# A change to a kernel

A Trainium2 kernel in Tile. Each change is traced through the code before it is run; then its result is given, and at the end why.

## The inputs

From the reference program:

~~~python
D_MODEL = 1024
BATCH = 1
SEQ = 256
DEPTH = 2
PLE_DIM = 256
BLOCK_Q = 128
DIFF_HEADS = 4
DIFF_DK = 64
DIFF_DV = 2 * DIFF_DK
RET_HEADS = 4
RET_DK = 64
RET_DV = 128
RET_CHUNK = 128
FOX_HEADS = 16
FOX_DH = D_MODEL // FOX_HEADS
REL_BUCKETS = 32
REL_MAX_DIST = 128
N_GROUPS = 4
EXPERTS_PER_GROUP = 4
N_EXPERTS = N_GROUPS * EXPERTS_PER_GROUP
TOP_K = 2
D_FF_EXPERT = D_MODEL // 2
DEEPNORM_ALPHA = (2 * DEPTH) ** 0.25
DEEPNORM_BETA = (8 * DEPTH) ** -0.25
LN_EPS = 1e-5
ROPE_BASE = 10000.0
A_QK = DIFF_HEADS * 2 * DIFF_DK
A_V = DIFF_HEADS * DIFF_DV
B_QK = RET_HEADS * RET_DK
B_V = RET_HEADS * RET_DV
EVEN_IN = 2 * A_QK + A_V + 2 * B_QK + 2 * B_V
EVEN_OUT = A_V + B_V
ODD_IN = 3 * FOX_HEADS * FOX_DH + FOX_HEADS
kernel_name = "hybrid_diffattn_retnet_fox_groupmoe"
~~~

The reference program's inputs, by name, type and shape:

~~~text
x: float32 [1, 256, 1024]
p: float32 [2, 1, 256, 256]
rel_bias: float32 [32, 4]
router_w: float32 [1024, 16]
even_w_in: float32 [1, 1024, 3072]
even_w_out: float32 [1, 1024, 1024]
even_lambda: float32 [1, 4, 64]
even_diff_norm: float32 [1, 128]
even_ret_norm: float32 [1, 128]
odd_w_in: float32 [1, 1024, 3088]
odd_b_forget: float32 [1, 16]
odd_w_out: float32 [1, 1024, 1024]
ln_mix_g: float32 [2, 1024]
ln_mix_b: float32 [2, 1024]
ln_ffn_g: float32 [2, 1024]
ln_ffn_b: float32 [2, 1024]
moe_w_gate: float32 [2, 16, 1024, 512]
moe_w_up: float32 [2, 16, 1024, 512]
moe_w_down: float32 [2, 16, 512, 1024]
ple_proj: float32 [2, 256, 1024]
ple_gate: float32 [2, 1024, 1024]
~~~

## The kernel

This version passes the check below. Parts that the changes do not touch are left out, as marked.

~~~python
import math
from contextlib import ExitStack
import numpy as np
import concourse.bass as bass
import concourse.tile as tile
from concourse import mybir
from concourse._compat import with_exitstack
F32 = mybir.dt.float32
FR = mybir.dt.float32r
BF = mybir.dt.bfloat16
F16 = mybir.dt.float16
I32 = mybir.dt.int32
U32 = mybir.dt.uint32
AF = mybir.ActivationFunctionType
OP = mybir.AluOpType
AX = mybir.AxisListType
XSLOT = (0, 1, 4), (3, 0, 4)
D = 1024
S = 256
FF = 512
NE = 16
CAP = 64
ALPHA = 4.0 ** 0.25
EPS = 1e-5
UP = 1024.0
LAM_INIT = 0.8 - 0.6 * math.exp(-0.3 * 0)
NEG = -1e30
DEPTH = 2
NBUF = 18
CUT = 2
NSPL = 4
PPAT = 5
FIXED, LIGHT = 6, 32
UNITS = [(0, 1), (2, 3), (4, 5), (6, 7), (8, 9), (12, 13, 14, 15), (10, 11)]
LAST = len(UNITS) - 1
PLACES = {20: "split", 21: "split", **{j + i: n for j in (14, 37, 58) for i, n in enumerate((0, 1, "late"))}, 79: 0, 22: 2}
EARLY = [("pg", DEPTH - 1, 0, 0), ("pg", DEPTH - 1, 0, 1), ("pg", DEPTH - 1, 1, 0)]
def moe_steps(l):
    def down(p, fh=(0, 1)):
        return [("d", l, e, h) for h in fh for e in UNITS[p]]
    out = []
# ... lines 42 to 61 left out
            def qk(g):
                return [("oqk", g, kh) for kh in range(2)]
            def v(h):
                return [("ov", h, kh) for kh in range(2)]
# ... lines 66 to 70 left out
PLAN = plan()
NCHUNK = len(PLAN)
def stored():
    moe = [(n, l, e, h) for l in range(DEPTH) for e in range(NE) for n in "gud" for h in range(2)]
    return moe + [k for k in PLAN if k not in set(moe)]
STORED = stored()
AT = {k: i for i, k in enumerate(STORED)}
PLACE = {}
# ... lines 79 to 85 left out
    def kn(w, k0, c0, nk=4, nc=512):
        return w[k0 * 128:(k0 + nk) * 128, c0:c0 + nc].reshape(nk, 128, nc).transpose(1, 0, 2)
# ... lines 88 to 108 left out
    def __init__(self, parts):
        self.n = 8 // len(parts)
        self.parts = [t.rearrange("p (k t) -> p k t", k=self.n) for t in parts]
    def __getitem__(self, at):
        p, k, t = at
        i = (k.start if isinstance(k, slice) else k) // self.n
        k = slice(k.start - i * self.n, k.stop - i * self.n) if isinstance(k, slice) else k - i * self.n
        return self.parts[i][p, k, t]
def t5_buckets():
    d = np.maximum(np.arange(256), 1).astype(np.float32)
    large = 16 + (np.log(d / np.float32(16)) / np.float32(math.log(8)) * np.float32(16)).astype(np.int32)
    large = np.minimum(large, 31)
    dist = np.arange(256)
    return np.where(dist < 16, dist, large)
C_ID, C_ONE, C_STR, C_CT, C_ST, C_J, C_STAY = 0, 128, 256, 384, 512, 640, 768
# ... lines 124 to 154 left out
P_MG, P_MB, P_FG, P_FB, P_DG, P_RG, P_BF, P_RW, P_WF, P_END = 0, 16, 32, 48, 64, 65, 66, 67, 323, 579
def params(inp):
    p = np.zeros((128, P_END), np.float32)
    def col(a):
        return a.reshape(2, 8, 128).transpose(2, 0, 1).reshape(128, 16)
# ... lines 160 to 172 left out
def trunk(ctx: ExitStack, tc, w, xT_d, pT_d, prm_d, rows_d, rb_d, cst_d, e_d, dt_d, out):
    nc = tc.nc
    PE, ACT, DVE, POOL = nc.tensor, nc.scalar, nc.vector, nc.gpsimd
    const = ctx.enter_context(tc.tile_pool(name="const", bufs=1))
    big = ctx.enter_context(tc.tile_pool(name="big", bufs=1))
    wp = ctx.enter_context(tc.tile_pool(name="wp", bufs=NBUF * CUT))
    wsp = ctx.enter_context(tc.tile_pool(name="wsp", bufs=NSPL))
    small = ctx.enter_context(tc.tile_pool(name="small", bufs=2))
    psum = ctx.enter_context(tc.tile_pool(name="psum", bufs=4, space=bass.MemoryType.PSUM))
    dram = ctx.enter_context(tc.tile_pool(name="dram", bufs=1, space=bass.MemoryType.DRAM))
    def bank(tag, dt=F32):
        return psum.tile([128, 512], dt, name=tag, tag=tag)
    ahead = {}
    pos = [0]
    def room(n=4):
        return [wp.tile([128, 2048 // CUT], F32, name="wt", tag="wt") for _ in range(n * CUT // 4)]
    def quarters(t):
        return [x[:, j:j + 512] for x in t for j in range(0, x.shape[-1], 512)]
    ranked = {}
    def source(key, c):
        if key[0] in ("g", "u", "d") and key[2] >= FIXED:
            l = key[1]
            of = w[(l * NE + FIXED) * 6:(l + 1) * NE * 6].rearrange("(x j) p c -> x j p c", j=6)
            if callable(ranked[l]):
                ranked[l] = ranked[l]()
            return of[bass.ds(ranked[l][key[2] - FIXED], 1), "gud".index(key[0]) * 2 + key[3], :, c]
        return w[AT[key], :, c]
    def fetch(n=1):
        for _ in range(n):
            i = pos[0]
            if i >= NCHUNK:
                return
            place = PLACE.get(i)
            if place == "split":
                t = [wsp.tile([128, 512], F32, name="wt", tag=g) for g in ("whi", "wlo") for _ in range(2)]
            elif place is None:
                t = room(2 if PLAN[i][0] == "pp" else 4)
            elif place == "late":
                t = [late[0].tile([128, 2048], F32, name="wt", tag="late")]
            else:
                t = [slot(XSLOT[PLAN[i][1]][place], "wt", shape=(128, 2048))]
            c = 0
            for part in t:
                n = part.shape[-1]
                m = 512 if PLAN[i][0] == "d" and PLAN[i][2] in UNITS[LAST] and PLAN[i][3] else n
                for j in range(0, n, m):
                    nc.sync.dma_start(out=part[:, j:j + m], in_=source(PLAN[i], slice(c + j, c + j + m)))
                c += n
            t = quarters(t)
            ahead[PLAN[i]] = t
            pos[0] += 1
    def take(key, drop=True):
        while key not in ahead:
            fetch()
        return ahead.pop(key) if drop else ahead[key]
    late = [None]
    stay = const.tile([128, C_END - C_STAY], F32, name="stay")
    prm = const.tile([128, P_END], F32, name="prm")
    def slot(i, name, dt=F32, shape=(128, 8, S)):
        return big.tile(list(shape), dt, name=name, tag=f"s{i}")
# ... lines 233 to 237 left out
    rb = const.tile([33, 4], F32, name="rb")
    scr = dram.tile([4, 384], F32, name="scr")
# ... lines 240 to 253 left out
    mhalf = const.tile([128, 8], F32, name="mhalf")
    DVE.memset(mhalf, -0.5)
    warm = const.tile([128, 1], F32, name="warm")
    def preload(after=None):
        with tc.issue_after(after.ins) if after else ExitStack():
            ACT.activation(warm, mhalf[:, 0:1], AF.Exp)
    preload()
    def staying(c, n):
        return stay[:, c - C_STAY:c - C_STAY + n]
    slots, i16, w4, sumr = staying(C_SL, 64), staying(C_I16, 16), staying(C_W4, 4), staying(C_R, 96)
    rw = prm[:, P_RW:P_RW + 256].rearrange("p (k e) -> p k e", k=8)
    wf = prm[:, P_WF:P_WF + 256].rearrange("p (k e) -> p k e", k=8)
    identr = const.tile([128, 128], FR, name="identr")
    ident = identr.bitcast(F32)
    sob = const.tile([128, 256], BF, name="sob")
    onesb, strictb = sob[:, 0:128], sob[:, 128:256]
    rc = const.tile([128, 16], F32, name="rc")
    def centred(l):
        t = wsp.tile([128, 512], F32, name="rt", tag="wlo")
# ... lines 273 to 283 left out
    def rsqrt(out_, in_):
        return POOL.tensor_tensor(out_, in_, mhalf[:, 0:in_.shape[-1]], op=OP.pow)
    def split(hi, lo, src, after=None, eng=None, first=None):
        with tc.issue_after(first.ins) if first else ExitStack():
            i = ACT.activation(hi, src, AF.Copy)
        with tc.issue_after(after.ins) if after else ExitStack():
            return i, (eng or DVE).tensor_tensor(lo, src, hi, op=OP.subtract)
    parted, held = {}, []
    def part(key, j, *how):
        if (key, j) not in parted:
            if held and not how:
                how = held.pop(0)
            parted[key, j] = wsplit(take(key, drop=j == 3)[j], *how)
        return parted[key, j]
    def prepare(keys, n=NSPL):
        for i in range(n):
            part(keys[i // 4], i % 4)
    def early(keys, after):
        for key in keys:
            for j in range(4):
                t = wp.tile([128, 2048 // CUT], FR, name="wf", tag="wt")
                hi, lo = t[:, 0:512], t[:, 512:1024]
                after = split(hi, lo, take(key, drop=j == 3)[j], after[1], None, after[0])
                parted[key, j] = hi, lo
        return after
    def wsplit(src, *how):
        hi = wsp.tile([128, 512], FR, name="whi", tag="whi")
        lo = wsp.tile([128, 512], FR, name="wlo", tag="wlo")
        split(hi, lo, src, *how)
        return hi, lo
    def mm3(o, wa, wb, start, stop):
        for i, (p, q) in enumerate(((0, 0), (1, 0), (0, 1))):
            PE.matmul(o, lhsT=wa[p], rhs=wb[q], start=start and i == 0, stop=stop and i == 2, skip_group_check=True)
    def halves(o):
        return [o[:, 0:256], o[:, 256:512]]
    def proj_T(outs, keys, x2, nblk, then={}, first=(0, 2)):
        ws = {}
        for k in range(8):
            ws[k] = part(keys[k // 4], k % 4)
            steps = [(k, b, i) for j in ((0, 1), (2,)) for b in range(nblk) for i in j] if k < 6 else \
                [(kk, b, i) for b in range(nblk) for kk in (6, 7) for i in range(3)] if k == 7 else []
            for kk, b, i in steps:
                m = PE.matmul(outs[b], lhsT=ws[kk][i % 2][:, b * 128:(b + 1) * 128], rhs=x2[i // 2][:, kk, :],
                              start=kk == 0 and b in first and i == 0, stop=kk == 7 and i == 2, skip_group_check=True)
            if k in then:
                then[k]()
        return m
    def proj_tok(banks, keys, x2, then={}):
        for k in range(8):
            w2 = part(keys[k // 4], k % 4)
            for tt in range(2):
                mm3(banks[tt], [t[:, k, tt * 128:(tt + 1) * 128] for t in x2], w2, k == 0, k == 7)
            if k in then:
                then[k]()
    def layer_norm_T(acc, dst, g0, b0, two, n2=None, residual=None, parts=None, copies=None, parting=None):
        st = [small.tile([128, 2, 6], F32, name="lnst") for _ in range(2)]
        pw = []
        m2 = small.tile([128, 2, 2], F32, name="lnmv", bufs=1)
        v2, r2, nm = [small.tile([128, 2], F32, name=n, bufs=1) for n in ("lnve", "lnrs", "lnnm")]
        def bn(tt, nh):
            DVE.bn_stats(st[tt][:, nh, :], acc[tt][nh])
        def stats(tt):
            tt = slice(tt, tt + 1) if tt is not None else slice(0, 2)
            for i in range(tt.start, tt.stop):
                DVE.bn_aggr(m2[:, i, :], st[i])
            i = DVE.tensor_scalar(v2[:, tt], m2[:, tt, 1], EPS / ALPHA ** 2, 1.0 if parts else UP ** -2, op0=OP.add,
                                  op1=OP.mult)
            pw.append(rsqrt(r2[:, tt], v2[:, tt]))
            return i
        def shift(tt):
            DVE.tensor_scalar(nm[:, tt:tt + 1], m2[:, tt, 0:1], r2[:, tt:tt + 1], -1.0, op0=OP.mult, op1=OP.mult)
        def scaled(tt, nh, o, eng):
            if eng is ACT:
                return ACT.activation(o, acc[tt][nh], AF.Identity, bias=nm[:, tt:tt + 1], scale=r2[:, tt:tt + 1])
            return DVE.tensor_scalar(o, acc[tt][nh], m2[:, tt, 0:1], r2[:, tt:tt + 1], op0=OP.subtract, op1=OP.mult)
        def own(tt):
            return [two.tile([128, 512], F32, name="tok", tag=("a", "aT", "sT", "sT")[2 * tt + nh], bufs=1 + tt)
                    for nh in range(2)]
        def scale(tt, tok, engs):
            shift(tt)
            for nh in range(2):
                scaled(tt, nh, tok[nh], engs[nh])
            return tok
        def transposed(src, j):
            pt = bank("w").rearrange("p (b t) -> p b t", b=4)
            for b in range(4):
                PE.transpose(pt[:, b, :], src[j][:, b * 128:(b + 1) * 128], ident)
            return pt
        def turn(tt, tok, j, eng):
            c = slice(tt * 128, (tt + 1) * 128)
            pt = transposed(tok, j)
            for b in range(4):
                k = 4 * j + b
                g, be = prm[:, g0 + k:g0 + k + 1], prm[:, b0 + k:b0 + k + 1]
                if eng is DVE:
                    DVE.tensor_scalar(dst[:, k, c], pt[:, b, :], g, be, op0=OP.mult, op1=OP.add)
                else:
                    ACT.activation(dst[:, k, c], pt[:, b, :], AF.Identity, bias=be, scale=g)
        def turn_parts(tok):
# ... lines 383 to 389 left out
            def evac(k, o):
                g, be = prm[:, g0 + k:g0 + k + 1], prm[:, b0 + k:b0 + k + 1]
                if o is ACT:
                    return ACT.activation((dst if k else parts[0])[:, k, :], pts[k], AF.Identity, bias=be, scale=g)
                return DVE.tensor_scalar(dst[:, k, :], pts[k], g, be, op0=OP.mult, op1=OP.add)
            def low(k, o):
                return o.tensor_tensor(parts[1][:, k, :], dst[:, k, :], parts[0][:, k, :], op=OP.subtract)
# ... lines 397 to 399 left out
            for ks in ((1,), (2, 3), (4, 5), (6, 7)):
                for k in ks:
                    with tc.issue_after(a.ins):
                        a = evac(k, ACT)
                k2 = slice(ks[0], ks[-1] + 1)
                with tc.issue_after(i.ins):
                    i = DVE.tensor_copy(parts[0][:, k2, :], dst[:, k2, :])
                j = low(k2, DVE if ks[0] < 4 else POOL)
# ... lines 408 to 413 left out
        if parts:
            for tt, nh in ((0, 0), (1, 0), (0, 1)):
                bn(tt, nh)
            with tc.issue_after(stats(0).ins):
                bn(1, 1)
            i = stats(1)
            with tc.issue_after(i.ins):
                shift(0)
                DVE.tensor_scalar(*copies[0], 0.5, None, op0=OP.mult)
            toks = [own(tt) for tt in range(2)]
            for nh in range(2):
                for tt, eng in enumerate((ACT, DVE)):
                    i = scaled(tt, nh, toks[tt][nh], eng)
            with tc.issue_after(i.ins):
                DVE.tensor_scalar(*copies[1], 0.5, None, op0=OP.mult)
            for j in range(3):
# ... lines 430 to 435 left out
        z = [two.tile([128, 512], F32, name="tok", tag="sT") for _ in range(2)]
# ... lines 437 to 453 left out
        def upper(tt, tok, nh, after):
            with tc.issue_after(after.ins):
                ACT.activation(n2[0][:, tt, nh * 512:(nh + 1) * 512], tok[nh], AF.Copy)
        def lower(tt, tok, nh, eng):
            c = slice(nh * 512, (nh + 1) * 512)
            return eng.tensor_tensor(n2[1][:, tt, c], tok[nh], n2[0][:, tt, c], op=OP.subtract)
# ... lines 460 to 463 left out
        def finish(after):
            for nh in range(2):
                upper(1, z, nh, after)
            for j in range(2):
                turn(1, z, j, ACT)
            def rest(behind):
                for nh in range(2):
                    with tc.issue_after(behind):
                        i = lower(1, z, nh, DVE)
                return i.ins
            return rest
        return lt, r2[:, 1:2], finish
    def logits_T(w32, xs, tiles=((0, S),)):
        o = bank("w")
        for t0, t1 in tiles:
            for k in range(8):
                for i, x in enumerate(xs):
                    j = k % 4
                    PE.matmul(o[32 * j:32 * j + 32, t0:t1], lhsT=w32[:, k, :], rhs=x[:, k, t0:t1],
                              start=t0 == 0 and k < 4 and i == 0, stop=k > 3 and i == len(xs) - 1,
                              tile_position=(0, 32 * j), skip_group_check=True)
        t = wsp.tile([128, 512], F32, name="lgT", tag="whi")[:, 0:256]
        return t, DVE.tensor_copy(t, o[:, 0:256])
    def even(x2, y2, acc):
        with ExitStack() as es:
            one = es.enter_context(tc.tile_pool(name="ev1", bufs=1))
            two = es.enter_context(tc.tile_pool(name="ev2", bufs=2))
            dt = one.tile([128, 4, 256], F32, name="dt")
            qka = slot(4, "qka")
            qaT, kaT = qka[:, 0:4, :], qka[:, 4:8, :]
            def heads_T(dst, c0, scale):
                keys = [("ein", c0, kh) for kh in range(2)]
                bk = [bank("acc") for _ in range(2)]
                proj_T([o for t in bk for o in halves(t)], keys, x2, 4)
                for i in range(2):
                    ACT.activation(dst[:, 2 * i:2 * i + 2, :].rearrange("p b t -> p (b t)"), bk[i], AF.Copy,
                                   scale=scale)
# ... lines 501 to 519 left out
            def a_scores(h):
                t = two.tile([128, 2, 384], F32, name="t")
# ... lines 522 to 530 left out
                nm = two.tile([128, 2, 2], F32, name="nm")
                DVE.tensor_reduce(nm[:, 1, :], t[:, :, 0:256], axis=AX.X, op=OP.max, negate=True)
                DVE.tensor_reduce(nm[:, 0, :], t[:, :, 256:384], axis=AX.X, op=OP.max, negate=True)
                rs = two.tile([128, 2, 2], F32, name="rs")
# ... lines 535 to 538 left out
                ri = two.tile([128, 2, 2], F32, name="ri", bufs=4)
                DVE.reciprocal(ri, rs)
                co = two.tile([128, 2], F32, name="co")
# ... lines 542 to 553 left out
            def tok(c0, then={}):
                keys = [("ein", c0, kh) for kh in range(2)]
                bk = [bank("acc") for _ in range(2)]
                proj_tok(bk, keys, x2, then)
                return bk
# ... lines 559 to 561 left out
            lsum = one.tile([128, 2], F32, name="lsum")
            lscr = two.tile([128, 2, 384], F32, name="t")[:, 0, 0:64]
# ... lines 564 to 567 left out
            lexp = one.tile([128, 2], F32, name="lexp")
            ACT.activation(lexp, lsum, AF.Exp)
            nlam = one.tile([128, 1], F32, name="nlam")
            DVE.tensor_tensor(nlam, lexp[:, 1:2], lexp[:, 0:1], op=OP.subtract)
            DVE.tensor_scalar(nlam, nlam, LAM_INIT, None, op0=OP.subtract)
            bias = one.tile([128, 4, 384], F32, name="bias")
# ... lines 574 to 613 left out
            sT = one.tile([128, 4, 384], F32, name="sT", tag="bias")
# ... lines 615 to 625 left out
            def pv(src, v, tt, h, o):
                q = slice(h * 128, (h + 1) * 128)
                PE.matmul(o[:, q], lhsT=src[tt], rhs=v[:, 0, q], start=True, stop=tt == 0)
                if tt:
                    PE.matmul(o[:, q], lhsT=src[2], rhs=v[:, 1, q], start=False, stop=True)
            yh, yl = slot(2, "yh", FR), slot(4, "yl", FR)
            y2.extend((yh, yl))
            gs = one.tile([128, 2], F32, name="gs")
            DVE.tensor_scalar(gs[:, 0:1], prm[:, P_DG:P_DG + 1], (1.0 - LAM_INIT) / ALPHA, None, op0=OP.mult)
            DVE.tensor_scalar(gs[:, 1:2], prm[:, P_RG:P_RG + 1], 1.0 / ALPHA, None, op0=OP.mult)
            def to_yT(src, k0, g, tt):
                pt = bank("w").rearrange("p (b t) -> p b t", b=4)
                for h in range(4):
                    PE.transpose(pt[:, h, :], src[:, h * 128:(h + 1) * 128], ident)
                c = slice(tt * 128, (tt + 1) * 128)
                i = ACT.activation(yh[:, k0:k0 + 4, c], pt, AF.Copy, scale=g)
                DVE.scalar_tensor_tensor(yl[:, k0:k0 + 4, c], pt, g, yh[:, k0:k0 + 4, c],
                                         op0=OP.mult, op1=OP.subtract)
                return i
            def a_val(tt):
# ... lines 646 to 648 left out
                ms = two.tile([128, 4], F32, name="ms")
                y = two.tile([128, 512], F32, name="ya", tag="t")
                for h in range(4):
                    ACT.activation(y[:, 0:128], o[:, h * 128:(h + 1) * 128], AF.Square, accum_out=ms[:, h:h + 1])
                ra = two.tile([128, 4], F32, name="ra")
                for h in range(4):
                    DVE.tensor_copy(ra[:, h:h + 1], apT[h][1][:, tt, 0:1])
                v = two.tile([128, 4], F32, name="v")
# ... lines 657 to 659 left out
                sc = two.tile([128, 4], F32, name="sc")
# ... lines 661 to 666 left out
            def b_val(tt):
# ... lines 668 to 670 left out
                st = two.tile([128, 4, 6], F32, name="bst")
                mv = two.tile([128, 4, 2], F32, name="bmv")
# ... lines 673 to 676 left out
                v = two.tile([128, 4], F32, name="bv")
                DVE.tensor_scalar(v, mv[:, :, 1], EPS, None, op0=OP.add)
                sc = two.tile([128, 4], F32, name="bsc")
                rsqrt(sc, v)
                y = two.tile([128, 512], F32, name="ya", tag="t")
# ... lines 682 to 686 left out
            ya = [a_val(tt) for tt in range(2)]
            def between(tt):
                to_yT(ya[tt], 0, gs[:, 0:1], tt)
                b_val(tt)
            gb = tok(2560, {5: lambda: between(0), 6: lambda: between(1)})
            for tt in range(2):
                ACT.activation(sg[:, tt, :], gb[tt], AF.Silu)
            x = whole(x2, (POOL, 0, 2), (POOL, 2, 4), (POOL, 4, 6), (POOL, 6, 8))
            for tt in range(2):
                DVE.tensor_tensor(yb[tt], yb[tt], sg[:, tt, :], op=OP.mult)
            out_proj(0, x, y2, acc, 0, 0)
            for tt in range(2):
                i = to_yT(yb[tt], 4, gs[:, 1:2], tt)
            preload(i)
            out_proj(0, x, y2, acc, 0, 1)
            for nh in range(2):
                out_proj(0, x, y2, acc, 1, nh)
    def whole(x2, *pieces):
        x = Blocks(room())
        for eng, k0, k1 in pieces:
            eng.tensor_tensor(x[:, k0:k1, :], *[t[:, k0:k1, :].bitcast(F32) for t in x2], op=OP.add)
        return x
    def out_proj(l, x, y2, acc, kh, nh, k0=0, k1=4):
        if not acc:
            for tt in range(2):
# ... lines 712 to 718 left out
        for kk in range(k0, k1):
            ws[kk] = part(("wo", l, kh, nh), kk)
            order = [(kk, tt) for tt in range(2)] if not (kh and nh) else \
                [(q, tt) for tt in range(2) for q in range(4)] if kk == 3 else []
            for q, tt in order:
                k = 4 * kh + q
                mm3(acc[tt][nh], [t[:, k, tt * 128:(tt + 1) * 128] for t in y2], ws[q], False, k == 7)
    def odd(x2, x, y2, acc):
        with ExitStack() as es:
            one = es.enter_context(tc.tile_pool(name="od1", bufs=1))
            two = es.enter_context(tc.tile_pool(name="od2", bufs=2))
            mask = one.tile([128, 256], BF, name="mask")
            POOL.memset(mask[:, 0:128], 0.0)
            DVE.tensor_scalar(mask[:, 128:256], strictb, -NEG, None, op0=OP.mult)
            sel = one.tile([96, 16], BF, name="sel")
# ... lines 734 to 736 left out
            def forget():
                pz = bank("w")
                PE.matmul(pz[0:96, 0:256], lhsT=sumr, rhs=zt.pop(), start=True, stop=True)
                bf = prm[0:96, P_BF:P_BF + 1]
                az, mz = [two.tile([128, 384], F32, name="z", tag="p", bufs=4)[0:96, 0:256] for _ in range(2)]
# ... lines 742 to 748 left out
                part = two.tile([128, 384], BF, name="z", tag="p", bufs=4)[0:96, 0:256]
# ... lines 750 to 754 left out
            cum3 = one.tile([96, 256], BF, name="cum3")
            v_sb = {}
            vv = slot(1, "vv", shape=(128, 4, 512))
            yh, yl = slot(2, "yh", FR), slot(4, "yl", FR)
            y2.extend((yh, yl))
            def values(vh):
                keys = [("ov", vh, kh) for kh in range(2)]
                bk = [bank("acc") for _ in range(2)]
                proj_tok(bk, keys, x2)
                v_sb[vh] = vv[:, 2 * vh:2 * vh + 2, :]
                for tt in range(2):
                    ACT.activation(v_sb[vh][:, tt, :], bk[tt], AF.Copy)
            def qk_proj(g, then={}):
                keys = [("oqk", g, kh) for kh in range(2)]
                bk = [bank("acc") for _ in range(2)]
                m = proj_T([o for t in bk for o in halves(t)], keys, x2, 4, then)
                q = two.tile([128, 2, 256], F32, name="qT")
                k = two.tile([128, 2, 256], F32, name="kT")
                ACT.activation(q.rearrange("p b t -> p (b t)"), bk[0], AF.Copy, scale=-0.125)
                ACT.activation(k.rearrange("p b t -> p (b t)"), bk[1], AF.Copy)
                return q, k, m
            def scores(g, b, q, k):
# ... lines 777 to 783 left out
                for i in range(2):
# ... lines 785 to 790 left out
                    nm = two.tile([128, 2], F32, name="nm", bufs=4)
                    p = two.tile([128, 384], F32, name="p", bufs=4)
# ... lines 793 to 795 left out
                    rs = two.tile([128, 2], F32, name="rs", bufs=4)
# ... lines 797 to 799 left out
                    ri = two.tile([128, 2], F32, name="ri", bufs=4)
# ... lines 801 to 805 left out
            def turn(ps):
                for i in range(2):
                    pt = bank("w")
                    p = ps[i]
                    PE.transpose(pt[:, 0:128], p[:, 256:384], ident)
                    PE.transpose(pt[:, 128:256], p[:, 0:128], ident)
                    PE.transpose(pt[:, 256:384], p[:, 128:256], ident)
                    if i:
                        ACT.activation(p, pt[:, 0:384], AF.Copy)
                    else:
                        DVE.tensor_copy(p, pt[:, 0:384])
# ... lines 817 to 830 left out
            def s1(i):
                pr[i] = scores(i // 2, i % 2, *qk[i // 2][:2])
            def t(i):
                turn(pr[i])
            def s2(i):
                values_T(i // 2, i % 2, pr.pop(i))
            def qk_next(g):
                prepare([("oqk", g, kh) for kh in range(2)])
            def v_next(vh):
                prepare([("ov", vh, kh) for kh in range(2)])
            def o_next(kh, nh):
                prepare([("wo", 1, kh, nh)])
            def o(kh, nh, k0, k1):
                out_proj(1, x, y2, acc, kh, nh, k0, k1)
            qk[0] = qk_proj(0, {6: lambda: zt.append(logits_T(wf, [x])[0])})
            v_next(0)
            with tc.issue_after(qk[0][2].ins):
                forget()
            values(0)
            qk_next(1)
            qk[1] = qk_proj(1, {1: lambda: s1(0)})
            v_next(1)
            t(0), s1(1), s2(0)
# ... lines 854 to 874 left out
    def router(l, lt, rstd, finish, keep, residual, two):
# ... lines 876 to 879 left out
        def new(shape, name, dt=F32):
            return small.tile([128] + shape, dt, name=name, bufs=1)
# ... lines 882 to 886 left out
        for tt, t in ((0, lg[:, 0, :]), (1, lq)):
            DVE.tensor_reduce(nm[:, tt:tt + 1], t, axis=AX.X, op=OP.max, negate=True)
            i = ACT.activation(ex[:, tt, :], t, AF.Exp, bias=nm[:, tt:tt + 1], accum_out=rs[:, tt:tt + 1])
        with tc.issue_after(lm.ins):
            residual(3, 8)
        rest = finish(i)
# ... lines 893 to 921 left out
        M = keep.tile([128, 2, 16], BF, name="r_M")
# ... lines 923 to 927 left out
        pm = PE.matmul(pv[:, 1, :], lhsT=strictb, rhs=M[:, 1, :], start=False, stop=True)
        with tc.issue_after(pm.ins):
            residual(12, 16)
        pos = keep.tile([128, 2, 16], F32, name="r_pos")
# ... lines 932 to 935 left out
        NS = NE - FIXED
        tmp = two.tile([128, 512], F32, name="r_tmp", tag="a", bufs=1)
# ... lines 938 to 942 left out
        rank = keep.tile([128, 16], U32, name="r_rank")
        spos = keep.tile([128, 2, 16], F32, name="r_spos")
        def arranged(out, in_):
            DVE.tensor_tensor(prod, perm[:, None].to_broadcast([128, 2, NS, NS]),
                              in_[:, :, None, FIXED:].to_broadcast([128, 2, NS, NS]), op=OP.mult)
            DVE.tensor_reduce(out[:, :, FIXED:], prod, axis=AX.X, op=OP.add)
        def order(behind):
            with tc.issue_after(behind):
                DVE.tensor_copy(load, cnt)
                DVE.scalar_tensor_tensor(key[:, 0, 0:NS], load[:, FIXED:], 16.0, i16[:, 0:NS], op0=OP.mult, op1=OP.subtract)
            DVE.tensor_scalar(key[:, 1, 0:NS], key[:, 0, 0:NS], -1.0, None, op0=OP.mult)
            for i in range(2):
                DVE.max(out=far[:, i, :], in_=key[:, i, 0:NS])
                DVE.max_index(out=rank[:, i * (NS - 4):i * (NS - 4) + 8], in_max=far[:, i, :], in_values=key[:, i, 0:NS])
            ranked[l] = lambda: nc.values_load_multi_w_load_instructions(
                rank[0:1, 0:NS], engines=[mybir.EngineType.SP], min_val=0, max_val=NS - 1,
                skip_runtime_bounds_check_because="indices of the largest of so many")[1]
            DVE.tensor_tensor(perm, i16[:, None, 0:NS].to_broadcast([128, NS, NS]),
                              rank[:, 0:NS, None].to_broadcast([128, NS, NS]), op=OP.is_equal)
            DVE.tensor_copy(spos[:, :, 0:FIXED], pos[:, :, 0:FIXED])
            arranged(spos, pos)
        def later():
# ... lines 965 to 974 left out
            gate = keep.tile([128, 2, 16], F32, name="r_gate")
            DVE.tensor_tensor(gate, eq[:, :, 0, :], eq[:, :, 1, :], op=OP.add)
            sgate = keep.tile([128, 2, 16], F32, name="r_sgate")
# ... lines 978 to 983 left out
            fm = small.tile([1, 16], F32, name="r_fm")
            DVE.tensor_tensor(fm, load[0:1], cap[0:1], op=OP.is_gt)
            fi = keep.tile([1, 1], I32, name="r_fi")
# ... lines 987 to 992 left out
    def moe(l, hT, n2, acc, keep, two, xs, residual, *lt):
# ... lines 994 to 998 left out
            def gather(q):
                sl[q] = two.tile([128, 2, 8 * CAP], F16, name="sel", tag="a" if q else "aT", bufs=1)[:, :, 0:4 * CAP]
                xg[q] = slot(xs, "xg")
                return select(q, sl[q])
            def together(q):
                us = UNITS[2 * q:2 * q + 2]
                return [us[0] + us[1]] if len(us) == 2 and us[1] == (us[0][-1] + 1, us[0][-1] + 2) else us
            def select(q, sel):
                c = 0
                for es in together(q):
                    n, p = len(es), pos if q == 0 else spos
                    s = LIGHT if es in UNITS and n == 4 else CAP
                    for tt in range(2):
                        i = DVE.tensor_tensor(sel[:, tt, c:c + n * s].rearrange("p (e s) -> p e s", e=n),
                                              slots[:, None, 0:s].to_broadcast([128, n, s]),
                                              p[:, tt, es[0]:es[0] + n, None].to_broadcast([128, n, s]), op=OP.is_equal)
                    c += n * s
                return i
            def rows(q, kbs):
                xt, sel = xg[q], sl[q]
                n = 128 * len(UNITS[2 * q:2 * q + 2])
                os = {kb: bank("w").rearrange("p (b s) -> p b s", b=2)[:, :, 0:n] for kb in kbs}
                for tj in ((0, 1, 2), (3,)):
                    for kb, b, i in [(kb, b, i) for kb in kbs for b in range(2) for i in tj]:
                        tt, j, k = i // 2, i % 2, 2 * kb + b
                        PE.matmul(os[kb][:, b, :], lhsT=n2[j][:, tt, k * 128:(k + 1) * 128], rhs=sel[:, tt, 0:n],
                                  start=b == 0 and i == 0, stop=i == 3, skip_group_check=True)
                for kb in kbs:
                    o = os[kb]
                    for b in range(2):
                        k = 2 * kb + b
                        g, be = prm[:, g0 + k:g0 + k + 1], prm[:, b0 + k:b0 + k + 1]
                        if kb % 2:
                            DVE.tensor_scalar(xt[:, k, 0:n], o[:, b, :], g, be, op0=OP.mult, op1=OP.add)
                        else:
                            ACT.activation(xt[:, k, 0:n], o[:, b, :], AF.Identity, bias=be, scale=g)
            def back(q, after=None):
                nonlocal og, sgate, fi
                if q == 0:
                    with tc.issue_after(after):
                        og, sgate, fi = later()
                s32 = two.tile([128, 2, 4 * CAP], F32, name="sel", tag="a", bufs=1)
                select(q, s32)
                o = bank("w").rearrange("p (b t) -> p b t", b=2)
                sg = bank("w")
                us = UNITS[2 * q:2 * q + 2]
                for b in range(len(us)):
                    for tt in range(2):
                        c = slice(b * 128, (b + 1) * 128)
                        PE.transpose(o[:, b, tt * 128:(tt + 1) * 128], s32[:, tt, c], ident)
                        PE.matmul(sg[:, 16 * b:16 * b + 16], lhsT=s32[:, tt, c], rhs=sgate[:, tt, :],
                                  start=tt == 0, stop=tt == 1, skip_group_check=True)
                st = two.tile([128, 2, 256], FR, name="sT")
                DVE.tensor_copy(st[:, 0:len(us)], o[:, 0:len(us)])
                sT[q] = st
                gg = two.tile([128, 2], F32, name="gg")
                if len(together(q)) < len(us):
                    for i in range(2):
                        r, c = slice(64 * i, 64 * i + 64), us[0][i]
                        DVE.tensor_scalar(gg[r], sg[r, c:c + 19:18], 1.0 / ALPHA, None, op0=OP.mult)
                else:
                    for b, es in enumerate(us):
                        n = 128 // len(es)
                        for i, e in enumerate(es):
                            r = slice(n * i, n * i + n)
                            DVE.tensor_scalar(gg[r, b:b + 1], sg[r, 16 * b + e:16 * b + e + 1], 1.0 / ALPHA, None, op0=OP.mult)
                gsl[q] = gg
            def gate_up(p, between, amid=None):
                ps = {}
                for n in ("g", "u"):
                    if n == "u" and between:
                        between()
                    ps[n] = o = bank("w")
                    ws = {}
                    for kh in range(2):
                        for i, e in enumerate(UNITS[p]):
                            ws[i, kh] = take((n, l, e, kh))
                    for k in range(8):
                        if n == "g" and k == 4 and amid:
                            amid()
                        for i in range(len(UNITS[p])):
                            m = 128 // len(UNITS[p])
                            c = (p % 2) * 128 + m * i
                            PE.matmul(o[m * i:m * i + m, :], lhsT=xg[p // 2][:, k, c:c + m],
                                      rhs=ws[i, k // 4][k % 4], start=k == 0, stop=k == 7)
                return ps
            def act(ps):
                a = two.tile([128, FF], F32, name="a", bufs=1)
                ACT.activation(a, ps["g"], AF.Silu)
                DVE.tensor_tensor(a, a, ps["u"], op=OP.mult)
                return a
            def act_T(p, a):
                pt = bank("w")
                for f in range(4):
                    PE.transpose(pt[:, f * 128:(f + 1) * 128], a[:, f * 128:(f + 1) * 128], ident)
                t = two.tile([128, 4, 128], F32, name="aT", bufs=1)
                DVE.tensor_copy(t.rearrange("p f s -> p (f s)"), pt)
                aT[p] = t
            def down(p):
                ws = {}
                for fh in range(2):
                    for i, e in enumerate(UNITS[p]):
                        ws[i, fh] = take(("d", l, e, fh))
                ob = [bank("w") for _ in range(2)]
                steps = [(f, nh, i) for f in range(4) for nh in range(2) for i in range(len(UNITS[p]))]
                m = 128 // len(UNITS[p])
                if p == LAST:
                    steps.sort(key=lambda s: (s[0] // 2, s[2]))
                for f, nh, i in steps:
                            PE.matmul(ob[nh][m * i:m * i + m, :], lhsT=aT[p][:, f, m * i:m * i + m],
                                      rhs=ws[i, f // 2][2 * (f % 2) + nh],
                                      start=f == 0, stop=f == 3)
                y2 = []
                gg = gsl[p // 2][:, p % 2:p % 2 + 1]
                for nh in range(2):
                    yh, yl = [wsp.tile([128, 512], FR, name=n, tag=n) for n in ("whi", "wlo")]
                    with ExitStack() as es:
                        if last:
                            for i in last:
                                es.enter_context(tc.issue_after(i.ins))
                        last[:] = (ACT.activation(yh, ob[nh], AF.Copy, scale=gg),
                                   DVE.scalar_tensor_tensor(yl, ob[nh], gg, yh, op0=OP.mult, op1=OP.subtract))
                    y2.append((yh, yl))
                return y2
            def scatter(p, y2):
                for nh in range(2):
                    for tt in range(2):
                        for i in range(2):
                            j = PE.matmul(acc[tt][nh], lhsT=sT[p // 2][:, p % 2, tt * 128:(tt + 1) * 128],
                                          rhs=y2[nh][i], start=False,
                                          stop=p == LAST and i == 1, skip_group_check=True)
                return j
            def overflow():
                T = two.tile
# ... lines 1133 to 1135 left out
                for j in range(4):
                    o = bank("w").rearrange("p (b t) -> p b t", b=2)
                    hT.append(wsp.tile([128, 2, S], F32, name="ohT", tag="wlo"))
# ... lines 1139 to 1148 left out
                with tc.For_i(0, 4 * NE) as it:
# ... lines 1150 to 1152 left out
                    for j in range(4):
                        gu[j] = wsp.tile([128, 4, 128], F32, name="ow", tag="whi")
# ... lines 1155 to 1162 left out
                    for i in range(2):
                        for k in range(8):
                            PE.matmul(o[:, i * S:(i + 1) * S], lhsT=gu[2 * i + k // 4][:, k % 4, :], rhs=hT[k // 2][:, k % 2, :],
                                      start=i == 0 and k == 0, stop=k == 7, skip_group_check=True)
                    at = T([128, S], F32, name="oa", tag="a", bufs=1)
                    ACT.activation(at, o[:, 0:S], AF.Silu)
                    DVE.tensor_tensor(at, at, o[:, S:2 * S], op=OP.mult)
                    DVE.tensor_tensor(at, at, ob[:, 0:S], op=OP.mult)
                    for nh in range(2):
                        wt = wsp.tile([128, 512], F32, name="ow", tag="whi")
# ... lines 1173 to 1176 left out
            def pp(half, pT, ppT):
                wpp = take(("pp", l, half))
                out = []
                if l == DEPTH - 1:
                    for tt in range(2):
                        pb = bank("w")
                        for k in range(2):
                            PE.matmul(pb, lhsT=pT[:, k, tt * 128:(tt + 1) * 128], rhs=wpp[k], start=k == 0, stop=k == 1)
                        out.append((ppT.rearrange("p (t h q) s -> p t h (q s)", t=2, h=2)[:, tt, half, :], pb))
                    return out
                for kb in (2 * half, 2 * half + 1):
                    pb = bank("w").rearrange("p (b t) -> p b t", b=2)
                    for b in range(2):
                        for k in range(2):
                            c = (2 * kb + b) % 4 * 128
                            PE.matmul(pb[:, b, :], lhsT=wpp[k][:, c:c + 128], rhs=pT[:, k, :],
                                      start=k == 0, stop=k == 1, skip_group_check=True)
                    out.append((ppT[:, 2 * kb:2 * kb + 2, :], pb))
                return out
            def broadcast():
                gb = slot(XSLOT[l][0], "gb", shape=(128, 2, 2, 512))
                for j, p in enumerate((P_FG, P_FB)):
                    for nh in range(2):
                        o = bank("w")
                        for b in range(4):
                            c = p + 8 * l + 4 * nh + b
                            PE.transpose(o[:, b * 128:(b + 1) * 128], prm[:, c:c + 1].to_broadcast([128, 128]), ident)
                        ACT.activation(gb[:, j, nh, :], o, AF.Copy)
                return gb
            gb = None
            chosen = gather(0)
            behind = rest(chosen.ins)
            rows(0, (0, 1))
            order(behind)
            for p in range(len(UNITS)):
                ps = gate_up(p, (lambda: act_T(0, a)) if p == 1 else
                             None if p % 2 else lambda: back(p // 2, chosen.ins),
                             None if p else lambda: rows(0, (2, 3)))
                a = act(ps)
                if p:
                    y2 = down(p - 1)
                    act_T(p, a)
                    scatter(p - 1, y2)
                if p == LAST and l == DEPTH - 1:
                    last[:] = early(EARLY, last)
                if p % 2 and p < LAST:
                    gather(p // 2 + 1)
                    rows(p // 2 + 1, (0, 1))
                    rows(p // 2 + 1, (2, 3))
                if p == 4:
                    fetch(11)
                    rv = nc.values_load(fi, min_val=0, max_val=1)
                    with tc.If(rv > 0):
                        overflow()
                if p == 5 and l + 1 < DEPTH:
                    centred(l + 1)
                if p == 5 and l == DEPTH - 1:
                    gb = broadcast()
                if p == PPAT:
                    pT = slot(XSLOT[l][1], "pT", shape=(128, 2, S))
                    nc.gpsimd.dma_start(out=pT, in_=pT_d[l])
                    ppT = keep.tile([128, 8, S], F32, name="ppT", tag="late")
                    for o in pp(0, pT, ppT):
                        DVE.tensor_scalar(*o, 0.5, None, op0=OP.mult)
            with tc.issue_after(scatter(LAST, down(LAST)).ins):
                return ppT, pp(1, pT, ppT), gb
    def ple(l, h2T, h22, ppT):
        x2 = slot(3, "xh", FR), slot(0, "xl", FR)
        x0 = Blocks(room())
        def gates(nh):
            keys = [("pg", l, nh, kh) for kh in range(2)]
            gb = [bank("acc") for _ in range(2)]
            proj_T([o for t in gb for o in halves(t)], keys, h22, 4)
            return gb
        def mix(g, nh, b):
            blk = slice(4 * nh + b, 4 * nh + b + 2)
            x = x0[:, blk, :]
            ACT.activation(x, g.rearrange("p (b t) -> p b t", b=2), AF.Tanh, scale=0.5)
            DVE.scalar_tensor_tensor(x, x, 1.0, ppT[:, blk, :], op0=OP.add, op1=OP.mult)
            DVE.tensor_tensor(x, x, h2T[:, blk, :], op=OP.add)
            split(*[t[:, blk, :] for t in x2], x)
        for nh, key in ((0, ("pg", l, 1, 0)), (1, ("oqk", 0, 0))):
            gb = gates(nh)
            prepare([key])
            for i, g in enumerate(gb):
                mix(g, nh, 2 * i)
        return x2, x0
    def ple_out(l, toks, after, h22, pp, gb):
# ... lines 1265 to 1267 left out
        def at(ts, tt, nh):
            c = 2 * tt + nh
            m = ts[0].shape[-1] // 512
            return ts[c // m][:, c % m * 512:(c % m + 1) * 512]
        for nh in range(2):
            for tt in range(2):
                o = at(h, tt, nh)
                with tc.issue_after(after.ins):
                    POOL.tensor_tensor(o, toks[tt][nh], gb[:, 0, nh, :], op=OP.mult)
                POOL.tensor_tensor(o, o, gb[:, 1, nh, :], op=OP.add)
        def mix(g, tt, nh, c, eng=DVE):
            x = at(xs, tt, nh)[:, c]
            ACT.activation(x, g, AF.Tanh, scale=0.5)
            DVE.scalar_tensor_tensor(x, x, 1.0, pp[:, tt, nh, c], op0=OP.add, op1=OP.mult)
            eng.tensor_tensor(x, x, at(h, tt, nh)[:, c], op=OP.add)
            nc.sync.dma_start(out=out[tt * 128:(tt + 1) * 128, 512 * nh + c.start:512 * nh + c.stop], in_=x)
        quarter = [slice(0, 256), slice(256, 512)]
        units = [[(tt, slice(0, 512)) for tt in range(2)], [(tt, c) for tt in range(2) for c in quarter]]
        for nh in range(2):
# ... lines 1287 to 1289 left out
            for k in range(8):
# ... lines 1291 to 1295 left out
                for kk, tt, i, j in steps:
                    PE.matmul(gs[j], lhsT=h22[i % 2][:, kk, tt * 128:(tt + 1) * 128], rhs=ws[kk][i // 2][:, units[nh][j][1]],
                              start=kk == 0 and i == 0, stop=kk == 7 and i == 2, skip_group_check=True)
            if nh == 0:
                prepare([("pg", l, 1, 0)])
            for i, (g, u) in enumerate(zip(gs, units[nh])):
                mix(g, u[0], nh, u[1], POOL if nh and i < 2 else DVE)
    x2 = slot(0, "xh", FR), slot(1, "xl", FR)
    for k0, k1 in ((0, 1), (1, 2), (2, 4), (4, 6), (6, 8)):
        split(*[t[:, k0:k1, :] for t in (*x2, x0)])
    for l in range(DEPTH):
        acc, y2 = [], []
        (even if l == 0 else odd)(*((x2,) if l == 0 else (x2, x0)), y2, acc)
        with ExitStack() as es:
            keep = es.enter_context(tc.tile_pool(name=f"mk{l}", bufs=1))
            two = es.enter_context(tc.tile_pool(name=f"mo{l}", bufs=2))
# ... lines 1312 to 1317 left out
            def residual(i0, i1):
                for i in range(i0, i1):
                    tt, k = i // 8, i % 8
                    if len(z2) == tt:
                        z2.append([bank("acc") for _ in range(2)])
                    PE.matmul(z2[tt][k // 4][:, (k % 4) * 128:(k % 4 + 1) * 128],
                              lhsT=hT[:, k, tt * 128:(tt + 1) * 128], rhs=ident, start=k % 4 == 0, stop=False,
                              skip_group_check=True)
# ... lines 1326 to 1330 left out
            toks = layer_norm_T(acc, h2T, P_FG + 8 * l, P_FB + 8 * l, two, parts=h22, copies=copies,
                         parting=lambda j, *how: part(("pg", l, 0, 0), j, *how))
            if l < DEPTH - 1:
                x2, x0 = ple(l, h2T, h22, ppT)
            else:
                ple_out(l, *toks, h22, ppT, gb)
def kernel(**inputs):
# ... lines 1338 to 1354 left out
    args = [nc.dram_tensor(k, v.shape, mybir.dt.from_np(v.dtype), kind="ExternalInput").ap() for k, v in arrays.items()]
    args.append(nc.dram_tensor("out_0_dram", (S, D), F32, kind="ExternalOutput").ap())
    with tile.TileContext(nc) as tc:
        trunk(tc, *args)
    r = run_bass_kernel_spmd(nc, [arrays], core_ids=[0])
    return r.results[0]["out_0_dram"].reshape(1, S, D)
~~~

## The check

Each version is built for the chip and then run in the instruction-level simulator with its race detector on. The run must end, and the outputs must be finite and agree with the reference within bounds. A version can fail by a data race, a semaphore race, a deadlock, NaN or inf, wrong values, a read of memory that it has not written, or a refusal by the build. The simulator fills memory that was never written with NaN and refuses most reads of bytes that still belong to an earlier tile. Tile gives a tile its slot at its first write; tiles of one tag take their slots in the order in which the code first writes them, while other ready work may be reordered; a deadlock over slots is found when the kernel is built.

## Change 1, to the kernel above

~~~diff
--- before.py
+++ after.py
@@ -1063,7 +1063,7 @@
                             r = slice(n * i, n * i + n)
                             DVE.tensor_scalar(gg[r, b:b + 1], sg[r, 16 * b + e:16 * b + e + 1], 1.0 / ALPHA, None, op0=OP.mult)
                 gsl[q] = gg
-            def gate_up(p, between, amid=None):
+            def gate_up(p, between, amid=None, soon=None):
                 ps = {}
                 for n in ("g", "u"):
                     if n == "u" and between:
@@ -1076,6 +1076,8 @@
                     for k in range(8):
                         if n == "g" and k == 4 and amid:
                             amid()
+                        if n == "g" and k == 2 and soon:
+                            soon()
                         for i in range(len(UNITS[p])):
                             m = 128 // len(UNITS[p])
                             c = (p % 2) * 128 + m * i
@@ -1208,15 +1210,16 @@
             behind = rest(chosen.ins)
             rows(0, (0, 1))
             order(behind)
+            y2 = {}
             for p in range(len(UNITS)):
                 ps = gate_up(p, (lambda: act_T(0, a)) if p == 1 else
                              None if p % 2 else lambda: back(p // 2, chosen.ins),
-                             None if p else lambda: rows(0, (2, 3)))
+                             None if p else lambda: rows(0, (2, 3)),
+                             (lambda: scatter(p - 2, y2.pop(p - 2))) if p > 1 else None)
                 a = act(ps)
                 if p:
-                    y2 = down(p - 1)
+                    y2[p - 1] = down(p - 1)
                     act_T(p, a)
-                    scatter(p - 1, y2)
                 if p == LAST and l == DEPTH - 1:
                     last[:] = early(EARLY, last)
                 if p % 2 and p < LAST:
@@ -1238,7 +1241,9 @@
                     ppT = keep.tile([128, 8, S], F32, name="ppT", tag="late")
                     for o in pp(0, pT, ppT):
                         DVE.tensor_scalar(*o, 0.5, None, op0=OP.mult)
-            with tc.issue_after(scatter(LAST, down(LAST)).ins):
+            y2[LAST] = down(LAST)
+            scatter(LAST - 1, y2[LAST - 1])
+            with tc.issue_after(scatter(LAST, y2[LAST]).ins):
                 return ppT, pp(1, pT, ppT), gb
     def ple(l, h2T, h22, ppT):
         x2 = slot(3, "xh", FR), slot(0, "xl", FR)
~~~

### Trace

1. The diff, hunk by hunk.
 - `gate_up` gains `soon=None`. No memory is touched.
 - Inside the `n == "g"` loop, `soon()` is called at `k == 2`, ahead of that trip's matmuls. It touches PE order only, between a `w` bank and the `acc` banks.
 - The main loop gets a dict `y2 = {}`. `scatter(p - 2, y2.pop(p - 2))` is the `soon` of `gate_up(p)` for `p > 1`. `y2[p - 1] = down(p - 1)` is kept, and the scatter after `act_T` goes. This touches the lifetimes of tags `whi` and `wlo` (pool `wsp`, `bufs=NSPL`, 4 each), of tag `sT` (bufs 2), and the four `acc` banks.
 - The tail has `y2[LAST] = down(LAST)`, then scatter of LAST-1, then scatter of LAST. It touches the same tags.

2. Indices and closures. `UNITS` has 7 entries, so LAST = 6.
 - p=0: `soon` is None and there is no down.
 - p=1: None, then y2[0] is stored.
 - p=2: scatter(0), then y2[1] is stored.
 - p=4: scatter(2), then y2[3].
 - p=6: scatter(4), then y2[5].
 - Tail: y2[6], scatter(5), scatter(6).
 Every unit is scattered once. The lambda is called inside the same trip, so its late-bound `p` has the right value. The `stop=p == LAST and i == 1` matmuls are still the last into `acc`. No key is missing.

3. PSUM. Does placing scatter between k=1 and k=2 of the gate group clear its bits? Gate matmuls write `ps["g"]`, a `bank("w")`, and scatter writes `acc[tt][nh]`, tag `acc`. The Trainium skill, on PSUM, says that a `first_mm` matmul clears bits only in the bank of its output, and scatter uses `start=False`. The groups are in different banks. Scatter allocates no bank, so the four `w` slots see no new demand. `start=False` with separate banks closes this.

4. `sT` slots, two of them. `back(q)` makes a new `sT` at p = 2q, in the `n == "u"` call, after `soon`.
 - back(1), p=2: sT[0] is live and sT[1] takes the other slot.
 - back(2), p=4: it needs the slot of sT[0], whose last reader is scatter(1), issued in gate_up(3).
 - back(3), p=6: it needs the slot of sT[1], whose last reader is scatter(3), issued in gate_up(5).
 Each reader is traced before the tile that replaces it. `gg` is read in `down`, whose place is unchanged. This tag has no cycle.

5. `whi` and `wlo` between consecutive downs. `down` first-writes two `yh` (`whi`) and two `yl` (`wlo`).
 - p=2: scatter(0) has been traced before down(1), so at most 2 + 2 of 4 are wanted, and the old pair can be released.
 - Tail: y2[5] holds 2 and y2[6] takes 2, exactly 4 of 4, then both scatters follow. It fits.
 On the plain path the delay costs no more than the pool holds.

6. What else writes `whi` or `wlo` while a y2 is held from down(p-1) to gate_up(p+1)? In loop order these are `overflow()` at p=4, `centred(l + 1)` at p=5 with l=0, and `early` at LAST. `early` uses `wp`, tag `wt`, through its own tile, so it adds none. `centred` makes one `wlo` tile next to the two of y2[4]; that is 3 of 4. Its body is partly left out, but the visible allocation fits. `fetch` makes `whi`/`wlo` tiles only for a chunk whose place is "split"; the filling of `PLACE` is left out, so nothing is claimed there. The overflow block remains.

7. `overflow` at p=4. Before the change the order at p=4 was `y2 = down(3)`, `act_T(4, a)`, `scatter(3, y2)`, then the `if p == 4` block. All readers of the four y2 tiles were traced before the block, so their slots could be freed ahead of it.
 After the change it is gate_up(4) with scatter(2) in it, `y2[3] = down(3)`, `act_T(4, a)`, then
 `with tc.If(rv > 0): overflow()`.
 scatter(3) is traced only in gate_up(5), after the block. On entry y2[3] holds 2 `whi` and 2 `wlo`, with a reader still to come.

8. How many `wlo` does overflow want at once? For `j in range(4)` it runs
 `hT.append(wsp.tile([128, 2, S], F32, name="ohT", tag="wlo"))`.
 The For_i body then reads `rhs=hT[k // 2][:, k % 2, :]` for k = 0..7, so all of hT[0] to hT[3] are read on every trip. All four must be live together across the loop. The lines that fill them are partly left out, but the tiles are read in the loop and belong to this call, so their first writes lie inside it.
 Slots: 4 `wlo`, minus 2 held by y2[3], leaves 2. ohT 0 and ohT 1 take those. ohT 2 has to wait for the release of a `yl` of y2[3].

9. Could that release come first? A release depends on every accessor of the tile. The readers are the matmuls of scatter(3) with `rhs=y2[nh][i]`, i = 1 for `yl`. They are written after the If in program order, and the If is scheduled as a discrete unit with nothing outside interleaved inside. Could the whole of scatter(3) be moved ahead of the unit? Its traced place is after the control flow, and the block's own matmuls into the same `acc[tt][nh]` likely keep it there; nothing in the printed code puts it earlier. So the block waits for a slot whose release lies beyond the block, and scatter(3) waits for the block to end.

10. Does the same hold for `whi`? In the loop `gu[j] = wsp.tile([128, 4, 128], F32, name="ow", tag="whi")` for j in 0..3, read as `gu[2 * i + k // 4]` for i in 0..1 and k in 0..7, so the body uses at least four. y2[3] holds 2 `yh`. The demand is 6 of 4 here too. This is a second, independent shortage.

11. Does a false run-time condition save it? `rv` is only known at run time, and slots are assigned when the kernel is built, with the body traced in either case. The shortage exists at l=0 already, whatever the inputs route.

12. Remaining place: ordering on the data itself. `pop` keeps the right pair, `acc` accumulation is a sum in which order matters only to rounding, and the `last` dependencies between downs are on ACT and DVE and do not name scatter. No wrong read was found there.

13. Weighing. Steps 2 to 6 leave the plain pipeline consistent. Steps 7 to 10 find a slot cycle on `wlo`, and again on `whi`, at p=4 of layer 0, independent of schedule timing and of input. It is met while slots are assigned, before any simulated value. The only uncertainty is whether scatter(3) could be scheduled ahead of the conditional block. The forecast is a deadlock over slots found by the build.

Verdict before the run: it deadlocks (chance of passing: 4 in 100).

### Result

The version deadlocked.

~~~text
DeadlockException: Deadlock detected!
Tile pT_2680 (needed by I-2681, InstDMACopy from kernel.py::1240) is waiting for a slot of tag 's1' of pool 'big' (bufs=1); all of that tag's slots are held by wt_2330.
Tile ohT_2376 (needed by I-2372, BassTileConditionalBlock from kernel.py::1232) is waiting for a slot of tag 'wlo' of pool 'wsp' (bufs=4); only 2 of that tag's slots are held (by wlo_2306, wlo_2310), but this control-flow block can't start until as many are free as its body uses.
Tile wt_2699 (needed by I-2701, InstDMACopy from kernel.py::219) is waiting for a slot of tag 'wt' (without tag= or offset=, a tile's tag is its name) of pool 'wp' (bufs=36); all of that tag's slots are held by wt_2320, wt_2321, wt_2324, wt_2325, wt_2334, wt_2335, wt_2338, wt_2339, wt_2342, wt_2343, wt_2346, wt_2347, wt_2350, wt_2351, wt_2354, wt_2355, wt_2519, wt_2520, wt_2523, wt_2524, wt_2527, wt_2528, wt_2531, wt_2532, wt_2535, wt_2536, wt_2574, wt_2575, wt_2578, wt_2579, wt_2582, wt_2583, wt_2586, wt_2587, wt_2683, wt_2698.
If the tiles on a line above must be live at the same time, raise bufs= for their tag or give some of them another tag.
  line 1362, in kernel: with tile.TileContext(nc) as tc:
~~~

## Trying a fix

Steps 7 to 9 found it: ohT_2376's block needs all of wlo's bufs=4 while wlo_2306 and wlo_2310, the yl pair of y2[3], hold 2. scatter(3) must precede the block; only there does the delay have to end early, so the other units keep theirs.

~~~diff
--- before.py
+++ after.py
@@ -1216,5 +1216,5 @@
                              None if p % 2 else lambda: back(p // 2, chosen.ins),
                              None if p else lambda: rows(0, (2, 3)),
-                             (lambda: scatter(p - 2, y2.pop(p - 2))) if p > 1 else None)
+                             (lambda: scatter(p - 2, y2.pop(p - 2))) if p - 2 in y2 else None)
                 a = act(ps)
                 if p:
@@ -1228,4 +1228,5 @@
                     rows(p // 2 + 1, (2, 3))
                 if p == 4:
+                    scatter(p - 1, y2.pop(p - 1))
                     fetch(11)
                     rv = nc.values_load(fi, min_val=0, max_val=1)
~~~

At p=4 the scatter of y2[3] is traced ahead of the block, so all four whi and wlo slots can be freed for it. At p=5 key 3 is gone and soon is None, so nothing is scattered twice. The remaining risk is centred at p=5 beside y2[4]: two wlo slots are left, one visible tile needs one, and its body is partly left out. The tail needs exactly four of four. A pass is likely. Chance of passing: 90 in 100.

The patched version passed the check.

The pass confirms that freeing the pair of `y2[3]` ahead of the block ends the deadlock; the patched version was not run on a chip. The patch gives up the delay for unit 3 in both layers: `scatter(3)` no longer stands inside `gate_up(5)`, while the other scatters keep their new places. No run tested the two hunks apart. The pass leaves the left-out body of `centred` unread.

## Why change 1 failed

The deciding rule comes from the message: this control-flow block could not start until as many `wlo` slots were free as its body uses, so a `wlo` tile whose last reader is written behind the block and cannot be moved ahead of it counts against it. Before the change, `scatter(p - 1, y2)` stood ahead of `with tc.If(rv > 0):`, and so the pair could be released first.

On a chip. The build stops while the instructions are being ordered, so no program exists and nothing reaches a chip.

The trace in hindsight. The forecast was right, and steps 7 to 9 decided it. Step 8 describes `ohT 2` as waiting inside the body, while the message puts the wait at the start of the block; the shortage is the same. The result settles step 9's doubt whether scatter(3) could be moved ahead of the block: it was not. Step 10's `whi` shortage is not named by the message; likely it is real, and the patched version frees that pair by the same scatter. Step 6 left the "split" places of `PLACE` open, and step 8 rested in part on left-out filling lines.

To carry over. When a change moves the last reader of a pooled tile to a later place, look for a control-flow block, such as `tc.If`, between the writer and the new place, and count the slots its body uses in that tag against those that the tiles still held on entry leave free.
